# A change to a kernel

A Trainium2 kernel in Tile. Each change is traced through the code before it is run; then its result is given, and at the end why.

## The inputs

From the reference program:

~~~python
D_MODEL = 1024
BATCH = 1
SEQ = 256
DEPTH = 2
N_MIXERS = 2
N_NSA_LAYERS = (DEPTH + N_MIXERS - 1) // N_MIXERS
N_SSD_LAYERS = DEPTH // N_MIXERS
NSA_HEADS = 16
NSA_HEAD_DIM = 64
NSA_KV_GROUPS = 4
NSA_HEADS_PER_GROUP = NSA_HEADS // NSA_KV_GROUPS
COMP_BLOCK = 32
COMP_STRIDE = 16
COMP_HIDDEN = 256
SEL_BLOCK = 64
N_SELECT = 16
N_LOCAL_BLOCKS = 2
WINDOW = 512
N_BRANCHES = 3
WIN_Q_BLOCK = 128
SEL_Q_BLOCK = 16
NSA_Q_DIM = NSA_HEADS * NSA_HEAD_DIM
NSA_KV_DIM = NSA_KV_GROUPS * NSA_HEAD_DIM
NSA_PROJ_DIM = NSA_Q_DIM + 2 * N_BRANCHES * NSA_KV_DIM + NSA_HEADS * N_BRANCHES
SSD_EXPAND = 2
SSD_D_INNER = SSD_EXPAND * D_MODEL
SSD_HEAD_DIM = 64
SSD_HEADS = SSD_D_INNER // SSD_HEAD_DIM
SSD_GROUPS = 4
SSD_STATE = 128
SSD_CONV = 4
SSD_CHUNK = 128
SSD_CONV_DIM = SSD_D_INNER + 2 * SSD_GROUPS * SSD_STATE
SSD_PROJ_DIM = SSD_D_INNER + SSD_CONV_DIM + SSD_HEADS
FFN_HIDDEN = 2816
FFN_CONV = 3
RMS_EPS = 1e-6
NEG_INF = -1e30
SEL_FORCE = 1e9
DEPTH_2 = 1
CHUNK = 64
def setup_inputs(seed=0):
    out = dict(first_inputs(seed))
    for name, value in second_inputs(seed + 1).items():
        if name != "x":
            out[name + "_2"] = value
    return out
def setup_inputs(seed=0):
    import zlib
    import numpy as np
    out = dict(_drawn_inputs(seed))
    spreads = {}
    factors = {'ssd_conv_b': 2.93,
     'ssd_d': 3.053,
     'mem_norm_2': 35.19,
     'norm_pre_mix_2': 3.568,
     'norm_post_mix_2': 6.568,
     'norm_pre_ffn_2': 14.532,
     'norm_post_ffn_2': 91.483,
     'gdn_out_norm_2': 75.183}
    for name, (base, spread) in spreads.items():
        noise = np.random.default_rng([zlib.crc32(name.encode()), seed]).standard_normal(out[name].shape)
        drawn = base * np.exp(spread * noise) if base else spread * noise
        out[name] = __import__('jax').numpy.asarray(drawn.astype(out[name].dtype))
    for name, factor in factors.items():
        out[name] = (out[name] * factor).astype(out[name].dtype)
    return out
~~~

## The kernel

This version passes the check below. Parts that the changes do not touch are left out, as marked.

~~~python
from collections import deque
from contextlib import ExitStack, contextmanager
import numpy as np
import concourse.bass as bass
import concourse.bacc as bacc
import concourse.tile as tile
from concourse import mybir
F32 = mybir.dt.float32
F32R = mybir.dt.float32r
BF16 = mybir.dt.bfloat16
AF = mybir.ActivationFunctionType
ALU = mybir.AluOpType
AX = mybir.AxisListType
PSUM = bass.MemoryType.PSUM
P = 128
S = 256
D = 1024
KT = D // P
FFN = 2816
NPAIR = FFN // P
# ... lines 21 to 27 stand in the diff
URGENT = 2000
HOLD = 4
# ... lines 30 to 33 left out
BF = (1.7, 1.8, 2.5, 0.0, 1.5, 1.2, 1.5, 1.3, 1.2, 1.5, 2.5, 1.5, 1.5, 2.5, 1.5, 1.5, 1.5, 1.5)
# ... lines 35 to 37 left out
TAP = 9
# ... lines 39 to 97 left out
PARAM_COLS = {}
# ... lines 99 to 117 left out
    for layer in range(2):
# ... lines 119 to 148 left out
def _arrays(inp):
    def fm(x):
        return x[0].T.reshape(KT, P, S).transpose(1, 0, 2).reshape(P, KT * S)
    def heads_rows(w):
# ... lines 153 to 158 stand in the diff
    out["nsa_up"] = _up(np.concatenate([w[:, 1024:2560], q], 1))
    out["nsa_gate"] = _tail(w[:, 2560:].reshape(D, 2, 2, 4, 3).transpose(0, 4, 1, 3, 2).reshape(D, 48))
    out["nsa_w1"] = inp["nsa_cmp_w1"][0].reshape(2, 2, 8, P, 256).transpose(0, 1, 3, 2, 4).reshape(4, P, SLAB)
    out["nsa_w2"] = inp["nsa_cmp_w2"][0].reshape(2, 2, P, 64).transpose(2, 0, 1, 3).reshape(P, 256)
    out["nsa_out"] = _down(heads_rows(inp["nsa_w_out"][0]))
    for layer in range(2):
# ... lines 165 to 184 left out
    for _ in a:
        yield
        for _ in range(n):
# ... lines 188 to 193 left out
class X:
    def __init__(self):
        self.hi, self.lo = [], []
        self.r = self.rb = self.tail = None
class Net:
# ... lines 199 to 202 left out
        self.cp = pool("cp", 1)
        self.wp = pool("wp", W_BUFS)
        self.xp = pool("xp", 1)
        self.np_ = pool("np", 2)
# ... lines 207 to 212 left out
        self.hold = ()
        self.rest = False
        self.pool_lo = 0
        self.lead = 0
        self.before_pool = None
        self.last = self.squared = ()
        self.stage = 0
        self.paces = deque()
    def tail(self, what, n):
        full = [self.cp.tile([P, KT * 48], dt, tag=f"tail{i}", name=self.nm("tail")) for i, dt in enumerate((F32, F32R, F32R))]
        raw, hi, lo = [v[:, :KT * n].rearrange("p (k n) -> p k n", k=KT) for v in full]
        self.nc.sync.dma_start(full[0][:, :KT * n], self.ap[what])
        return raw, hi, lo, full[0]
    def nm(self, s):
        self.n += 1
        return f"{s}_{self.n}"
    def bank(self, kind="b"):
        if kind == "acc":
            return self.pa.tile([P, 512], F32, tag="acc", name=self.nm("acc"))
        return self.pb.tile([P, 512], F32, tag=kind, name=self.nm(kind))
# ... lines 233 to 235 left out
    def pc(self, name, i=0, n=1):
        o, first = PARAM_COLS[name] + i, PARAM_COLS["rest"]
        return self.par0[:, o:o + n] if o < first else self.par[:, o - first:o - first + n]
# ... lines 239 to 245 left out
        one = max(m, n) / 2400 + 0.002 if lhsT.dtype != F32 else 2 * max(m * 2, n * 2) / 2400 + 0.004
        self.pe += one
        self.nc.tensor.matmul(out, lhsT, rhs, start=start, stop=stop, skip_group_check=True)
    def tr(self, out, in_):
        self.pe += 0.107
        n = in_.shape[0]
        self.nc.tensor.transpose(out, in_, self.c("ident", n)[:, :n])
    def add(self, label, gen):
        self.q.append((label, gen))
    def fill(self, us):
        goal = self.pe + us
        while self.q and self.pe < goal:
            self._step()
# ... lines 259 to 270 left out
        before, self.lead = self.lead, lead
# ... lines 272 to 274 left out
    def run(self, gen):
        for _ in gen:
            pass
# ... lines 278 to 284 left out
    def split(self, src, hi, lo, lo_engine=None):
        self.nc.scalar.activation(hi, src, AF.Copy)
        return (lo_engine or self.nc.vector).tensor_sub(lo, src, hi.bitcast(F32))
    def raw(self, name, s):
        raw = self.wp.tile([P, SLAB], F32, tag="raw", name=self.nm("raw"), bufs=RAW_BUFS)
        self.nc.sync.dma_start(raw, self.ap[name][s])
        return raw
# ... lines 292 to 305 stand in the diff
                tail = self.tail(*tail)
        def prepare(k):
            sl = slice(k % 4 * S, k % 4 * S + 2 * S)
            for s in range(2):
                self.split(raws[s][:, k * S:k * S + 2 * S], *(w[:, sl] for w in ws[s][k // 4]))
            if k == 0 and tail is not None:
                self.split(*tail[:3])
        return ws, prepare, tail
    def pair(self):
        return [self.wp.tile([P, 1024], F32R, tag=f"w{e}", name=self.nm(f"w{e}")) for e in ("hi", "lo")]
    def halves(self, raw):
        hi, lo = self.pair()
        self.nlo += 1
        with self.after(*self.hold) as st:
            st.enter_context(self.tc.high_priority(offset=W_AHEAD))
            pool = self.pool_lo and self.nlo % self.pool_lo == 0
            if pool and self.before_pool is not None:
                st.enter_context(self.tc.issue_after(self.before_pool.ins))
            self.split(raw, hi, lo, self.nc.gpsimd if pool else None)
        return hi, lo
    def wk(self, w, k, cs):
        return [t.rearrange("p (k c) -> p k c", k=4)[:, k % 4, cs] for t in w[k // 4]]
    def mm3(self, ps, whi, wlo, xhi, xlo, start, stop):
        self.mm(ps, whi, xhi, start, False)
        self.mm(ps, whi, xlo, False, False)
        self.mm(ps, wlo, xhi, False, stop)
    def up(self, name, s, x, evac, tok=False):
        w = self.slab(name, s)
        ps = self.bank("u")
        for c in range(2):
            cs = slice(c * P, c * P + P)
            out = ps[:, c * S:c * S + S]
            for k in range(KT):
                if tok:
                    self.mm3(out, x.hi[k][:, cs], x.lo[k][:, cs], *self.wk(w, k, slice(0, S)), k == 0, k == KT - 1)
                else:
                    self.mm3(out, *self.wk(w, k, cs), x.hi[k], x.lo[k], k == 0, k == KT - 1)
# ... lines 343 to 358 stand in the diff
                    first and tt == 0, last and tt == 1)
    def rpow(self, ps, gain=1.0, eps=EPS, pool=None):
        nc = self.nc
        pool = pool or self.np_
        ms = pool.tile([P, 2], F32, tag="ms", name=self.nm("ms"))
        self.mean = nc.vector.tensor_scalar(ms, ps[:, :2], eps, None, op0=ALU.add)
        r = pool.tile([P, 2], F32, tag="rs", name=self.nm("rs"), bufs=3)
        self.before_pool = nc.gpsimd.tensor_tensor(r, ms, self.mhalf.to_broadcast([P, 2]), op=ALU.pow)
        if gain != 1.0:
# ... lines 368 to 374 stand in the diff
        pr = self.bank()
        for tt in range(2):
            self.mm(pr[:, tt * P:tt * P + P], r[:, tt:tt + 1].to_broadcast([P, P]), self.c("ident"))
        return pr
    @contextmanager
    def after(self, *instructions):
        with ExitStack() as st:
            for ins in instructions:
                st.enter_context(self.tc.issue_after(ins.ins))
            yield st
    @contextmanager
    def urgent(self):
# ... lines 387 to 453 stand in the diff
            if tail is not None:
                tail = self.tail(*tail)
# ... lines 456 to 486 stand in the diff
                if k == KT - 1:
                    self.hold += (pool,)
            return dve
        def products(k):
            for w, ps, tk in zip(ws, pss, tok):
                for c in range(2):
                    cs = slice(c * P, c * P + P)
                    out = ps[:, c * S:c * S + S]
                    first, last = k == 0 and c == 0, k == KT - 1 and c == 1
                    if tk:
                        self.mm3(out, x.hi[k][:, cs], x.lo[k][:, cs], *self.wk(w, k, slice(0, S)), first, last)
                    else:
                        self.mm3(out, *self.wk(w, k, cs), x.hi[k], x.lo[k], first, last)
# ... lines 500 to 512 left out
        with self.urgent():
            for k in range(KT if left is None else 0):
                first(k)
                if k % 2 == 0:
                    prepare(k)
                self.hold = second(k),
# ... lines 519 to 540 stand in the diff
        with self.urgent():
            nc.scalar.activation(x.rb, pr[:, :S], AF.Copy)
        self.hold = ()
        for e, ps in zip(evacs, pss):
# ... lines 545 to 548 left out
    def scaled(self, pool, ps, rb, tag="p", bufs=2):
# ... lines 550 to 553 left out
    def conv(self, u, p, w, i, taps, bias=None, pool=None):
# ... lines 555 to 563 left out
        for sh in range(1 if pool is None else 2, taps):
            nc.vector.scalar_tensor_tensor(u[:, sh:], p[:, :S - sh], col(taps - 1 - sh), u[:, sh:], op0=ALU.mult, op1=ALU.add)
    def silu2(self, out, u, th):
        self.nc.scalar.activation(th, u, AF.Tanh, scale=0.5)
# ... lines 568 to 570 left out
        t = lambda s: pool.tile([P, n], F32, tag=f"sp{s}", name=self.nm("sp" + s), bufs=1)
        ab, e, z, w, p, o = t("ab"), t("e"), t("z"), t("w"), t("p"), t("o")
        nc.vector.scalar_tensor_tensor(ab, x, -1.0, x, op0=ALU.mult, op1=ALU.max)
        nc.scalar.activation(e, ab, AF.Exp, scale=-1.0)
# ... lines 575 to 585 left out
    def start(self):
        nc = self.nc
# ... lines 588 to 600 stand in the diff
        self.ones_g = mk("ones_g", 1, 1.0 / (4 * 512))
        self.ones_1 = mk("ones_1", 1, 1.0)
        self.ones_h = self.cp.tile([P, 1], F32, tag="ones_h", name="ones_h")
        nc.scalar.activation(self.ones_h, self.ones[:, :1], AF.Copy, scale=1.0 / P)
        self.mhalf = mk("mhalf", 1, -0.5)
# ... lines 606 to 614 left out
        nc.vector.tensor_copy(self.sel8, self.c("sel8", 40))
    def _fill(self, name, n, v):
# ... lines 617 to 623 stand in the diff
            ys = {}
            def act(j):
                def evac(ps, x):
                    p = self.scaled(fp, ps, x.rb)
# ... lines 628 to 633 left out
                    sg, y, yhi, ylo = t("sg"), t("y"), t("yhi", F32R, 6), t("ylo", F32R, 6)
                    last = nc.scalar.activation(sg, ug, AF.Silu)
                    nc.vector.tensor_mul(y, uv, sg)
                    self.last = last, self.split(y, yhi, ylo)
                    ys[j] = (yhi, ylo)
# ... lines 639 to 656 stand in the diff
                    next(prepare, None)
                self.run(up(j, x))
                if j >= LAG:
# ... lines 660 to 668 stand in the diff
        mm = self.mm
        with self.tc.tile_pool(name="nsa", bufs=1) as ap:
            t = lambda s, shape, dt=F32, b=1: ap.tile(shape, dt, tag=s, name=self.nm(s), bufs=b)
# ... lines 672 to 678 left out
            def blocks(v):
                def evac(ps, x):
                    p = self.scaled(ap, ps, x.rb, "fp", 1)
                    for g in range(4):
                        e = slice(64 * (g % 2), 64 * (g % 2) + 64)
                        q = p[e, g // 2, :].rearrange("p (n m r) -> p r m n", n=16, m=8)
                        for r in range(2):
                            pos = self.pc(f"cpos{v}{r}", 0, 16)
                            for half in range(2):
                                hs = slice(8 * half, 8 * half + 8)
                                nc.vector.tensor_tensor(F[v][64 * r:64 * r + 64, hs, g, :15], q[:, r, :, half:half + 15],
                                                        pos[e, hs, None].to_broadcast([64, 8, 15]), op=ALU.add)
                return evac
# ... lines 692 to 701 left out
            def queries(s):
                def evac(ps, x):
                    for c in range(2):
# ... lines 705 to 711 stand in the diff
            eg, rn, r8 = t("eg", [P, 2, 48]), t("rn", [P, 2]), t("r8", [P, 2])
# ... lines 713 to 716 left out
            for tt in range(2):
                nc.scalar.activation(eg[:, tt], x.tail[:, 64 * tt:64 * tt + 48], AF.Exp, scale=rn[:, tt:tt + 1])
            nc.vector.tensor_scalar(eg, eg, 1.0, None, op0=ALU.add)
# ... lines 720 to 725 stand in the diff
            for gp in range(2):
                nc.vector.memset(kc[gp], 0.0)
# ... lines 728 to 809 left out
            def gather(gp, qt):
# ... lines 811 to 848 left out
                po3 = po.rearrange("p (h q) -> p h q", h=4)
                qs = slice(qt * P, qt * P + P)
                ohi, olo = os[gp]
# ... lines 852 to 868 stand in the diff
            each(0, 1)
# ... lines 870 to 876 left out
            out = project(0)
            for _ in range(NSA_OUT):
# ... lines 879 to 887 stand in the diff
        with self.tc.tile_pool(name="ssd", bufs=1) as sp:
            t = lambda s, shape, dt=F32, b=1: sp.tile(shape, dt, tag=s, name=self.nm(s), bufs=b)
            out = {}
            def convsilu(key, i, b=1):
                def evac(ps, x):
                    p = self.scaled(sp, ps, x.rb)
                    u, o = t("u", [P, 2, S], b=2), t(key if b == 1 else key[0], [P, 2, S], b=b)
                    for c in range(2):
                        self.conv(u[:, c], p[:, c], "scw", i + c, 4, "scb", self.np_.tile([P, S], F32, tag="sq", name=self.nm("tap"), bufs=3) if c < TAP else None)
                    self.silu2(o, u, p)
                    out[key] = o
                return evac
            def gate(key):
                def evac(ps, x):
                    u, o = self.scaled(sp, ps, x.rb), t("z", [P, 2, S], b=4)
                    self.silu2(o, u, t("u", [P, 2, S], b=2))
                    out[key] = o
                return evac
# ... lines 906 to 912 stand in the diff
                xd = t("xd", [P, 64])
                for tt in range(2):
                    nc.vector.scalar_tensor_tensor(xd[:, 32 * tt:32 * tt + 32], x.tail[:, 64 * tt:64 * tt + 32], x.r[:, tt:tt + 1],
                                                   self.pc("sdtb", 0, 32), op0=ALU.mult, op1=ALU.add)
# ... lines 917 to 945 left out
            def products(g):
                B, C = out[f"B{g // 2}"][:, g % 2], out[f"C{g // 2}"][:, g % 2]
                ps = self.bank()
                mm(ps[:, :S], B[:, :P], C)
                mm(ps[:, S:384], B[:, P:], C[:, P:])
                cbg = t("cb", [P, 3 * P], b=2)
                nc.scalar.activation(cbg[:, :S], ps[:, :S], AF.Copy, scale=0.25)
                nc.vector.scalar_tensor_tensor(cbg[:, S:], ps[:, S:384], 0.25, self.c("tri"), op0=ALU.mult, op1=ALU.mult)
# ... lines 954 to 967 stand in the diff
                for e in range(2):
# ... lines 969 to 1016 left out
            for g in range(4):
                xdt = t("xdt", [P, 2, 8, 64], b=2)
                if g == 0:
                    self.add("B1", up(2, x, convsilu("B1", 18)))
                cb[g] = products(g)
                if g < 3:
# ... lines 1023 to 1028 stand in the diff
                with self.tc.high_priority(offset=W_FIRST):
                    ws = [weights(g, 0)]
# ... lines 1031 to 1058 left out
                else:
                    self.fill(SE)
# ... lines 1061 to 1069 stand in the diff
        x = X()
        mt = t("memT", [P, KT, S])
        nc.sync.dma_start(mt, self.ap["memT"].rearrange("p (k s) -> p k s", k=KT))
        tot = t("msum", [P, S])
        def prepare():
# ... lines 1075 to 1108 left out
        up = lambda i: self.up("mem_kv", 2 * tokens + i, x, (values if tokens else keys)(i), tok=tokens)
        self.add("mem", chain(up(0), up(1)))
        return prepare()
    def gdn(self, left):
# ... lines 1113 to 1115 left out
        with self.tc.tile_pool(name="gdn", bufs=1) as gp:
            t = lambda s, shape, dt=F32, b=1: gp.tile(shape, dt, tag=s, name=self.nm(s), bufs=b)
            spare = lambda tag, b, shape=[P, S]: self.np_.tile(shape, F32, tag=tag, name=self.nm("g" + tag), bufs=b)
            kn, qn = t("kn", [P, 8, S]), t("qn", [P, 8, S])
            kg, rw, bv = t("kg", [P, 2, 8, P]), t("rw", [P, 2, 8, P]), {}
            def conv2(o, i):
                def evac(ps, x):
                    p, u = self.scaled(gp, ps, x.rb), t("u", [P, 2, S], b=2)
                    for c in range(2):
                        self.conv(u[:, c], p[:, c], "gcw", i + c, 4, pool=spare("sq", 3) if c < TAPG else None)
                    self.silu2(o() if callable(o) else o, u, p)
# ... lines 1127 to 1145 stand in the diff
                        mm(ps[:, tt * S:tt * S + S], qm[h][:, tt * P:tt * P + P], self.mk[:, h])
                    p3 = ps.rearrange("p (t m) -> p t m", t=2)
                    mx, den = t("mx", [P, 2], b=2), t("den", [P, 2], b=2)
                    nc.vector.tensor_reduce(mx, p3, axis=AX.X, op=ALU.max)
                    nc.vector.scalar_tensor_tensor(mx, mx, -1.0, rsc, op0=ALU.mult, op1=ALU.mult)
                    p = spare("psq", 2, [P, 512]).rearrange("p (t m) -> p t m", t=2)
                    for tt in range(2):
                        nc.scalar.activation(p[:, tt], p3[:, tt], AF.Exp, scale=rsc[:, tt:tt + 1], bias=mx[:, tt:tt + 1],
                                             accum_out=den[:, tt:tt + 1])
# ... lines 1155 to 1158 left out
                def turn(h):
                    pt = self.bank()
                    for k in range(2):
                        for tt in range(2):
                            self.tr(pt[:, k * S + tt * P:k * S + tt * P + P], ps_[h][:, tt, k * P:k * P + P])
                    pts_[h] = t("u", [P, 512], b=2)
                    nc.scalar.activation(pts_[h], pt, AF.Copy)
                def weigh(h):
# ... lines 1167 to 1175 stand in the diff
                    if h < 4:
                        scores(h)
                        yield
# ... lines 1179 to 1352 left out
            T, U = m("et"), m("U")
# ... lines 1354 to 1402 left out
            for tt in range(2):
                for hg in range(2):
                    self.pace()
                    ps = self.bank()
                    for i in range(4):
                        h = 4 * hg + i
# ... lines 1409 to 1414 stand in the diff
            self.need("b3")
            sts = t("et", [P, 2, 4, P])
            pos = {}
            def scan(hg):
                H = [4 * hg + i for i in range(4)]
                for i, h in enumerate(H):
                    po = pos[h] = self.bank("acc")
# ... lines 1422 to 1471 left out
            norm(0)
            scan(1)
# ... lines 1474 to 1503 stand in the diff
        net = Net(tc, ctx, ap, out)
        net.start()
        net.stage = STAGES.index(stages[0])
        left = None
        if "nsa" in stages:
            with net.ahead(LEAD_N):
# ... lines 1510 to 1522 stand in the diff
                        if f"ffn{i}" not in stages:
                            with tc.tile_pool(name="mem", bufs=1) as mp:
                                net.run(net.mem_kv(mp, kv, i == 1))
                                net.drain()
# ... lines 1527 to 1539 stand in the diff
def kernel(**inputs):
    from concourse.bass_utils import run_bass_kernel_spmd
    inp = {k: np.asarray(v) for k, v in inputs.items()}
    arrays = _arrays(inp)
# ... lines 1544 to 1547 stand in the diff
~~~

## The check

Each version is built for the chip and then run in the instruction-level simulator with its race detector on. The run must end, and the outputs must be finite and agree with the reference within bounds. A version can fail by a data race, a semaphore race, a deadlock, NaN or inf, wrong values, a read of memory that it has not written, or a refusal by the build. The simulator fills memory that was never written with NaN and refuses most reads of bytes that still belong to an earlier tile. Tile gives a tile its slot at its first write; tiles of one tag take their slots in the order in which the code first writes them, while other ready work may be reordered; a deadlock over slots is found when the kernel is built.

## Change 1, to the kernel above

~~~diff
--- before.py
+++ after.py
@@ -21,7 +21,7 @@
 EPS = 1e-6
 SLAB = 2048
 LAG = 4
-WARM = (3, 4, 16)
+WARM = (4, 8, 16)
 RAW_BUFS = 3
 W_BUFS = 5
 STAGES = ("nsa", "ffn0", "ssd", "ffn1", "gdn", "ffn2")
@@ -153,6 +153,10 @@
         return w.reshape(2, 2, 4, 64, -1).transpose(0, 2, 1, 3, 4).reshape(D, -1)
     out = {"consts": CONSTS, "consts16": _consts16(), "params": _pack_params(inp)}
     out["xT"] = fm(inp["x"])
+    out["xtok"] = inp["x"][0].reshape(2, P, D).transpose(1, 0, 2).reshape(P, 2 * D)
+    posts = [inp["norm_gains"][layer, s] for layer in range(2) for s in (1, 3)]
+    posts += [inp["norm_post_mix_2"][0], inp["norm_post_ffn_2"][0]]
+    out["post_gains"] = np.broadcast_to(np.stack(posts)[:, None, :], (len(posts), P, D))
     out["memT"] = fm(inp["mem_2"])
     w = inp["nsa_w_in"][0]
     q = heads_rows(w[:, :1024].T).T
@@ -292,14 +296,14 @@
     def slab(self, name, s):
         raw = self.raw(name, s)
         return [self.halves(raw[:, c * 1024:c * 1024 + 1024]) for c in range(2)]
-    def first_slabs(self, name, tail):
+    def first_slabs(self, name, tail, src):
         nc = self.nc
         raws = [self.wp.tile([P, SLAB], F32, tag="raw", name=self.nm("raw"), bufs=RAW_BUFS) for _ in range(2)]
         ws = [[self.pair() for _ in range(2)] for _ in range(2)]
         nc.sync.dma_start(self.par0, self.ap["params"][:, :self.par0.shape[1]])
         for k in range(0, KT, 2):
             sl = slice(k * S, k * S + 2 * S)
-            nc.sync.dma_start(self.hx[:, k:k + 2], self.ap["xT"][:, sl].rearrange("p (k s) -> p k s", k=2))
+            nc.sync.dma_start(src[k // 2], self.ap["xT"][:, sl].rearrange("p (k s) -> p k s", k=2))
             for s in range(2):
                 nc.sync.dma_start(raws[s][:, sl], self.ap[name][s][:, sl])
             if k == 0 and tail is not None:
@@ -343,16 +347,13 @@
                 if k % 2:
                     yield
         evac(ps, x)
-    def down(self, w, kk, accs, y, first, last, after=None):
-        whi, wlo = w[kk]
-        for o in range(KT):
-            cs = slice(o * P, o * P + P)
-            self.mm3(accs[o // 2][:, (o % 2) * S:(o % 2) * S + S], whi[:, cs], wlo[:, cs], *y,
-                     first and o % 2 == 0, last and o % 2 == 1)
-            if o % 2:
-                if after is not None:
-                    after(o // 2)
-                yield
+    def down(self, w, accs, y, first, last, tts=(0, 1)):
+        for tt in tts:
+            ts = slice(tt * P, tt * P + P)
+            for half in range(2):
+                cs = slice(512 * half, 512 * half + 512)
+                self.mm3(accs[2 * tt + half], y[0][:, ts], y[1][:, ts], w[0][:, cs], w[1][:, cs], first, last)
+                yield 2 * tt + half
     def stat(self, ps, sq, first, last, ones=None):
         for tt in range(2):
             self.mm(ps[:, tt:tt + 1], sq[:, tt * P:tt * P + P], self.ones_d if ones is None else ones,
@@ -368,7 +369,7 @@
             nc.vector.tensor_scalar(r, r, gain, None, op0=ALU.mult)
         return r
     def warm(self, n):
-        ps = self.bank() if n else None
+        ps = self.bank("u") if n else None
         for _ in range(n):
             self.mm(ps[:, :P], self.ones, self.ones)
     def rbank(self, r):
@@ -387,67 +388,53 @@
         E = mybir.EngineType
         with self.tc.manual_schedule(engines={E.Activation, E.DVE, E.Pool}), self.tc.high_priority(offset=URGENT):
             yield
-    def post(self, accs):
-        ps = [None]
-        sqs = []
-        def after(j):
-            if ps[0] is None:
-                ps[0] = self.bank()
-                sqs.append(self.np_.tile([P, S], F32, tag="psum", name=self.nm("psum"), bufs=1))
+    def gains(self, pool, tag="gains"):
+        self.gain_row = pool.tile([P, D], F32, tag=tag, name=self.nm("gains"))
+        self.nc.sync.dma_start(self.gain_row, self.ap["post_gains"][self.stage])
+    def leave(self, items, accs):
+        nc = self.nc
+        left = X()
+        left.r = self.np_.tile([P, 2], F32, tag="xr", name=self.nm("xr"))
+        ss, sh, ms, r = [self.np_.tile([P, n], F32, tag=f"post{i}", name=self.nm("post")) for i, n in enumerate((4, 2, 4, 2))]
+        for tt in range(2):
+            for n, (w, y) in enumerate(items):
+                last = n == len(items) - 1
+                for half in self.down(w, accs, y, False, last, (tt,)):
+                    if last:
+                        with self.urgent():
+                            junk = self.np_.tile([P, 512], F32, tag="psq", name=self.nm("psq"), bufs=2)
+                            self.squared = nc.scalar.activation(junk, accs[half], AF.Square, scale=1 / 32, accum_out=ss[:, half:half + 1])
+            one = slice(tt, tt + 1)
             with self.urgent():
-                if j == 3:
-                    for c in range(2):
-                        sqs.append(self.np_.tile([P, S], F32, tag="sq", name=self.nm("psq"), bufs=3))
-                        self.squared = self.nc.scalar.activation(sqs[-1], accs[j][:, c * S:c * S + S], AF.Square),
-                    return
-                sq = self.np_.tile([P, 512], F32, tag="psq", name=self.nm("psq"), bufs=2)
-                self.nc.scalar.activation(sq, accs[j], AF.Square)
-                if j == 0:
-                    self.nc.vector.tensor_add(sqs[0], sq[:, :S], sq[:, S:])
-                for c in range(2 if j else 0):
-                    self.summed = self.nc.vector.tensor_add(sqs[0], sqs[0], sq[:, c * S:c * S + S])
-        def finish():
-            for i in range(3):
-                self.stat(ps[0], sqs[(i + 1) % 3], i == 0, i == 2)
-            return ps[0]
-        return after, finish
-    def leave(self, accs, finish, gain):
-        nc = self.nc
-        t1 = [self.np_.tile([P, S], F32, tag="t1", name=self.nm("t1"), bufs=KT) for _ in range(KT)]
-        def gained(k):
-            nc.vector.tensor_scalar(t1[k], accs[k // 2][:, (k % 2) * S:(k % 2) * S + S], self.pc(gain, k), None, op0=ALU.mult)
-        with self.after(self.summed), self.urgent():
-            for k in range(5):
-                if k == 3:
-                    r = self.rpow(finish())
-                    self.squared += self.mean,
-                gained(k)
-        self.fill(BF[3 * self.stage + 2])
+                t1 = []
+                for half in range(2):
+                    t1.append(self.np_.tile([P, 512], F32, tag="t1", name=self.nm("t1"), bufs=4))
+                    nc.vector.tensor_tensor(t1[half], accs[2 * tt + half], self.gain_row[:, 512 * half:512 * half + 512], op=ALU.mult)
+                nc.vector.scalar_tensor_tensor(ms[:, one], ss[:, 2 * tt:2 * tt + 1], EPS, ss[:, 2 * tt + 1:2 * tt + 2], op0=ALU.add, op1=ALU.add)
+                nc.gpsimd.tensor_tensor(r[:, one], ms[:, one], self.mhalf, op=ALU.pow)
+                for half in range(2):
+                    h = self.h[tt][:, 512 * half:512 * half + 512]
+                    self.added = nc.vector.scalar_tensor_tensor(h, t1[half], r[:, one], h, op0=ALU.mult, op1=ALU.add)
+                    if self.stage == len(STAGES) - 1:
+                        nc.sync.dma_start(self.out[:, D * tt + 512 * half:D * tt + 512 * half + 512], h)
+            def stat(one=one, tt=tt):
+                junk = self.np_.tile([P, D], BF16, tag="psq", name=self.nm("psq"), bufs=2)
+                nc.scalar.activation(junk, self.h[tt], AF.Square, scale=1 / 32, accum_out=sh[:, one])
+                nc.vector.tensor_scalar(ms[:, 2 + tt:3 + tt], sh[:, one], EPS, None, op0=ALU.add)
+                self.before_pool = nc.gpsimd.tensor_tensor(left.r[:, one], ms[:, 2 + tt:3 + tt], self.mhalf, op=ALU.pow)
+            left.stat = stat
+        if self.stage < len(STAGES) - 1:
+            self.fill(BF[3 * self.stage + 2])
         self.covered = len(self.q) > 0
-        self.warm(WARM[0])
-        rb = self.rbank(r)
         self.drain()
-        if not self.covered:
-            self.warm(WARM[1])
         self.stage += 1
-        return t1, rb, gained
-    def add_h(self, k, left):
-        t1, rb, gained = left
-        nc = self.nc
-        mul = lambda j: nc.vector.tensor_tensor(t1[j], t1[j], rb[:, :S], op=ALU.mult)
-        if k == 0:
-            mul(0)
-        if k < KT - 1:
-            mul(k + 1)
-        (nc.gpsimd if k % 2 else nc.vector).tensor_add(self.h[k], self.h[k], t1[k])
-        if 5 <= k + 4 < KT:
-            gained(k + 4)
+        return left
     def enter(self, left, src, gain, name, evacs, tail=None, tok=(False, False), then=None):
         nc = self.nc
         x = X()
         self.nlo = 0
         if left is None:
-            ws, prepare, tail = self.first_slabs(name, tail)
+            ws, prepare, tail = self.first_slabs(name, tail, src)
             self.start_rest()
             self.warm(WARM[2])
         else:
@@ -456,31 +443,38 @@
                 self.split(*tail[:3])
             raws = [self.raw(name, s) for s in range(2)]
             ws = [[], []]
-            for c in range(2):
-                for s in range(2):
-                    last = c * s == 1
-                    if last:
-                        self.hold = self.squared
-                    self.pool_lo = last
-                    with self.urgent() if last and not self.covered else ExitStack():
-                        ws[s].append(self.halves(raws[s][:, c * 1024:c * 1024 + 1024]))
             self.hold = ()
             self.pool_lo = 0
+            quarter = lambda c, s: ws[s].append(self.halves(raws[s][:, c * 1024:c * 1024 + 1024]))
+            for c, s in ((0, 0), (0, 1), (1, 0)):
+                quarter(c, s)
         pss = [self.bank("acc") for _ in range(2)]
-        st = self.bank()
+        if left is None:
+            st = self.bank()
         sqs = []
+        turned = {}
+        def turn(k, tt):
+            if k // 2 not in turned:
+                turned[k // 2] = self.bank()
+            o = k % 2 * S + tt * P
+            self.tr(turned[k // 2][:, o:o + P], self.h[tt][:, k * P:k * P + P])
+        def feature(k):
+            h, l = [self.xp.tile([P, S], F32R, tag=f"x{e}{k}", name=self.nm(f"x{e}")) for e in ("hi", "lo")]
+            x.hi.append(h)
+            x.lo.append(l)
+            ps = turned[k // 2][:, k % 2 * S:k % 2 * S + S]
+            act = nc.scalar.activation(h, ps, AF.Copy, scale=self.pc(gain, k))
+            return act, nc.vector.scalar_tensor_tensor(l, ps, self.pc(gain, k), h.bitcast(F32), op0=ALU.mult, op1=ALU.subtract)
         def first(k):
-            if left is not None:
-                self.add_h(k, left)
             h = self.xp.tile([P, S], F32R, tag=f"xhi{k}", name=self.nm("xhi"))
             x.hi.append(h)
-            return nc.scalar.activation(h, src[k], AF.Copy, scale=self.pc(gain, k))
+            return nc.scalar.activation(h, src[k // 2][:, k % 2], AF.Copy, scale=self.pc(gain, k))
         def second(k):
             l = self.xp.tile([P, S], F32R, tag=f"xlo{k}", name=self.nm("xlo"))
             x.lo.append(l)
-            dve = nc.vector.scalar_tensor_tensor(l, src[k], self.pc(gain, k), x.hi[k].bitcast(F32), op0=ALU.mult, op1=ALU.subtract)
+            dve = nc.vector.scalar_tensor_tensor(l, src[k // 2][:, k % 2], self.pc(gain, k), x.hi[k].bitcast(F32), op0=ALU.mult, op1=ALU.subtract)
             sq = self.np_.tile([P, S], F32, tag="sq" if k else "sqs", name=self.nm("sq"), bufs=3 if k else 1)
-            nc.scalar.activation(sq, src[k], AF.Square)
+            nc.scalar.activation(sq, src[k // 2][:, k % 2], AF.Square)
             sqs.append(sq)
             if k:
                 pool = nc.gpsimd.tensor_add(sqs[0], sqs[0], sq)
@@ -519,22 +513,37 @@
                 products(k)
                 if TAIL_IN and tail is not None:
                     next(rest)
-            for k in range(0 if left is None else KT + 1):
-                if k < KT:
-                    act = first(k)
-                if k:
-                    dve = second(k - 1)
-                    products(k - 1)
+        if left is not None:
+            for k in range(4):
+                turn(k, 0)
+            if not self.covered:
+                self.warm(WARM[1])
+            for k in range(4):
+                turn(k, 1)
+        with self.urgent():
+            for k in range(0 if left is None else KT):
+                new = feature(k)
+                if k == 1:
+                    quarter(1, 1)
+                if k == 3:
+                    left.stat()
+                products(k)
+                if k in (1, 3):
+                    for j in range(4):
+                        turn(k + 3 + j % 2, j // 2)
                 if k == HOLD:
-                    self.hold = act, dve
+                    self.hold = new
         if tail is not None:
             self.add("tail", rest)
         if then is not None:
             then(x)
         self.fill(BF[3 * self.stage])
-        self.stat(st, sqs[0], True, True)
-        with self.urgent():
-            x.r = self.rpow(st)
+        if left is None:
+            self.stat(st, sqs[0], True, True)
+            with self.urgent():
+                x.r = self.rpow(st)
+        else:
+            x.r = left.r
         self.fill(BF[3 * self.stage + 1])
         pr = self.rbank(x.r)
         x.rb = self.np_.tile([P, S], F32, tag="rb", name=self.nm("rb"))
@@ -588,13 +597,13 @@
         n = PARAM_COLS["rest"]
         self.par0 = self.cp.tile([P, n], F32, tag="par0", name="par0")
         self.par = self.cp.tile([P, self.ap["params"].shape[1] - n], F32, tag="par", name="par")
-        hx = self.cp.tile([P, KT, S], F32, tag="h", name="h")
+        h = self.cp.tile([P, 2, D], F32, tag="h", name="h")
         self.cst = self.cp.tile([P, CONSTS.shape[1]], F32, tag="cst", name="cst")
         self.c16 = self.cp.tile([P, 3 * P], BF16, tag="c16", name="c16")
         self.sel32 = self.cp.tile([64, 32], F32R, tag="sel32", name="sel32")
         self.sel8 = self.cp.tile([40, 8], F32R, tag="sel8", name="sel8")
-        self.hx = hx
-        self.h = [hx[:, k, :] for k in range(KT)]
+        self.hfull = h
+        self.h = [h[:, tt] for tt in range(2)]
         mk = lambda name, n, v: self._fill(name, n, v)
         self.ones = mk("ones", P, 1.0)
         self.ones_d = mk("ones_d", 1, 1.0 / D)
@@ -617,7 +626,7 @@
         t = self.cp.tile([P, n], F32, tag=name, name=name)
         self.nc.vector.memset(t, v)
         return t
-    def ffn(self, i, conv, left, gain_pre, gain_post, mem=None):
+    def ffn(self, i, conv, left, gain_pre, mem=None):
         nc = self.nc
         with self.tc.tile_pool(name=f"ffn{i}", bufs=3) as fp:
             t = lambda s, dt=F32, b=2: fp.tile([P, S], dt, tag=s, name=self.nm(s), bufs=b)
@@ -639,18 +648,20 @@
                 return evac
             up = lambda j, x: self.up(f"ffn_up{i}", j, x, act(j))
             wd, accs = [None], []
-            def down(j, after=None):
+            def down(j):
                 if j == 0:
                     accs.extend(self.bank("acc") for _ in range(4))
                 if j % 2 == 0:
                     wd[0] = self.slab(f"ffn_down{i}", j // 2)
-                self.run(self.down(wd[0], j % 2, accs, ys.pop(j), j == 0, j == NPAIR - 1, after))
-            x = self.enter(left, self.h, gain_pre, f"ffn_up{i}", [act(0), act(1)], then=lambda x: self.add("up2", up(2, x)))
+                if j < NPAIR - 2:
+                    self.run(self.down(wd[0][j % 2], accs, ys.pop(j), j == 0, False))
+            x = self.enter(left, None, gain_pre, f"ffn_up{i}", [act(0), act(1)], then=lambda x: self.add("up2", up(2, x)))
             self.pool_lo = POOL_LO
             self.need("up2")
             for j in range(3, NPAIR):
                 if j == POOL_TO:
                     self.pool_lo = 0
+                    self.gains(fp)
                     if mem is not None:
                         prepare = self.mem_kv(fp, mem, i == 1)
                 if j >= POOL_TO and mem is not None:
@@ -660,9 +671,7 @@
                     down(j - LAG)
             for j in range(NPAIR - LAG, NPAIR - 1):
                 down(j)
-            after, finish = self.post(accs)
-            down(NPAIR - 1, after)
-            return self.leave(accs, finish, gain_post)
+            return self.leave([(wd[0][j % 2], ys.pop(j)) for j in (NPAIR - 2, NPAIR - 1)], accs)
     def nsa(self, left):
         nc = self.nc
         self.paces = deque(NF)
@@ -705,7 +714,8 @@
                         nc.scalar.activation(qT[2 * s + c], ps[:, c * S:c * S + S], AF.Copy)
                 return evac
             up = lambda s, x, e, **k: self.up("nsa_up", s, x, e, **k)
-            x = self.enter(left, self.h, "gain00", "nsa_up", [blocks(0), blocks(1)], ("nsa_gate", 48),
+            hx = [t("p1", [P, 2, S], b=8) for _ in range(KT // 2)]
+            x = self.enter(left, hx, "gain00", "nsa_up", [blocks(0), blocks(1)], ("nsa_gate", 48),
                            then=lambda x: self.add("k0", up(2, x, keys(0))))
             nc.sync.dma_start(w2, self.ap["nsa_w2"].rearrange("p (v j d) -> p v j d", v=2, j=2))
             self.need("k0")
@@ -720,6 +730,7 @@
             self.run(up(3, x, values(0), tok=True))
             self.run(up(4, x, keys(1)))
             self.run(up(5, x, values(1), tok=True))
+            nc.sync.dma_start(self.hfull, self.ap["xtok"].rearrange("p (t d) -> p t d", t=2))
             hid = t("hid", [P, 2, 2, 4, 16])
             kc = [t(f"kc{gp}", [P, 32]) for gp in range(2)]
             vc = t("vc", [16, 4, 64])
@@ -852,17 +863,17 @@
                 nc.scalar.activation(ohi[:, :, qs], po3, AF.Copy)
                 nc.vector.tensor_sub(olo[:, :, qs], po3, ohi.bitcast(F32)[:, :, qs])
             accs = []
-            def project(gp, after=None):
+            y = lambda gp, k: (os[gp][0][:, k, :], os[gp][1][:, k, :])
+            def project(gp, n=2):
                 if not accs:
                     accs.extend(self.bank("acc") for _ in range(4))
-                for s in range(2):
+                for s in range(n):
                     w = self.slab("nsa_out", gp * 2 + s)
                     for kk in range(2):
-                        k = 2 * s + kk
-                        yield from self.down(w, kk, accs, (os[gp][0][:, k, :], os[gp][1][:, k, :]), gp + k == 0, gp + k == 4,
-                                             after if k == 3 else None)
+                        yield from self.down(w[kk], accs, y(gp, 2 * s + kk), gp + s + kk == 0, False)
             each = lambda gp, qt: [(scores(gp, qt, hh, e), self.pace()) for hh in range(4) for e in range(2)]
             compressed(0)
+            self.gains(ap, "F0")
             self.add("q3", up(9, x, queries(3)))
             each(0, 0)
             self.add("g00", gather(0, 0))
@@ -879,9 +890,9 @@
                 next(out)
             self.add("g11", between(gather(1, 1), out, 1))
             self.drain()
-            after, finish = self.post(accs)
-            self.run(project(1, after))
-            return self.leave(accs, finish, "gain01")
+            self.run(project(1, 1))
+            w = self.slab("nsa_out", 3)
+            return self.leave([(w[kk], y(1, 2 + kk)) for kk in range(2)], accs)
     def ssd(self, left):
         nc = self.nc
         mm = self.mm
@@ -906,7 +917,7 @@
             up = lambda s, x, e: self.up("ssd_up", s, x, e)
             xs = lambda g, s, x: up(4 + 2 * g + s, x, convsilu(f"x{g}{s}", 4 * g + 2 * s, 4))
             zs = lambda g, s, x: up(12 + 2 * g + s, x, gate(f"z{g}{s}"))
-            x = self.enter(left, self.h, "gain10", "ssd_up", [convsilu("B0", 16), convsilu("C0", 20)], ("ssd_dt", 32),
+            x = self.enter(left, None, "gain10", "ssd_up", [convsilu("B0", 16), convsilu("C0", 20)], ("ssd_dt", 32),
                            then=lambda x: (setattr(self, "pool_lo", POOL_E), self.add("z00", zs(0, 0, x))))
             self.pool_lo = POOL_P
             with self.tc.high_priority(offset=URGENT // 2):
@@ -954,14 +965,13 @@
                 return cbg
             cb = {}
             accs, ys = [], {}
-            def project(g, after=None):
+            def project(g, n=2):
                 if not accs:
                     accs.extend(self.bank("acc") for _ in range(4))
-                for s in range(2):
+                for s in range(n):
                     w = self.slab("ssd_out", 2 * g + s)
                     for kk in range(2):
-                        k = 2 * s + kk
-                        yield from self.down(w, kk, accs, ys[g][k], g + k == 0, g + k == 6, after if g + k == 6 else None)
+                        yield from self.down(w[kk], accs, ys[g][2 * s + kk], g + s + kk == 0, False)
             def weights(g, i):
                 ee = t("ee", [P, 2, 3 * P], b=2)
                 pr = self.bank()
@@ -1023,6 +1033,7 @@
                     for s in range(2):
                         self.add(f"x{g + 1}{s}", xs(g + 1, s, x))
                 if g == 1:
+                    self.gains(sp)
                     self.add("C1", up(3, x, convsilu("C1", 22)))
                 for s in range(g == 0, 2):
                     self.add(f"z{g}{s}", zs(g, s, x))
@@ -1061,9 +1072,9 @@
                     normed(g)
                     self.drain()
             self.pool_lo = 0
-            after, fin = self.post(accs)
-            self.run(project(3, after))
-            return self.leave(accs, fin, "gain11")
+            self.run(project(3, 1))
+            w = self.slab("ssd_out", 7)
+            return self.leave([(w[kk], ys[3][2 + kk]) for kk in range(2)], accs)
     def mem_kv(self, mp, kv, tokens):
         nc = self.nc
         t = lambda s, shape, dt=F32, b=1: mp.tile(shape, dt, tag=s, name=self.nm(s), bufs=b)
@@ -1127,19 +1138,20 @@
                 return evac
             up = lambda s, x, e: self.up("gdn_up", s, x, e)
             two = lambda a, s: a[:, 2 * s:2 * s + 2]
-            x = self.enter(left, self.h, "norm_pre_mix_2", "gdn_up", [conv2(two(kn, 0), 8), conv2(two(kn, 1), 10)], ("gdn_ab", 16),
+            x = self.enter(left, None, "norm_pre_mix_2", "gdn_up", [conv2(two(kn, 0), 8), conv2(two(kn, 1), 10)], ("gdn_ab", 16),
                            then=lambda x: (setattr(self, "pool_lo", POOL_E), self.add("k2", up(2, x, conv2(two(kn, 2), 12)))))
             self.pool_lo = POOL_PG
             self.need("k2")
             qm, ymem, zs = {}, [], []
             def q_mem(s):
                 def evac(ps, x):
+                    both = spare("t1", 4, [P, 2, S])
                     for c in range(2):
-                        qm[2 * s + c] = spare("t1", KT)
+                        qm[2 * s + c] = both[:, c]
                         nc.scalar.activation(qm[2 * s + c], ps[:, c * S:c * S + S], AF.Copy)
                 return evac
             def attention():
-                ps_, pts_ = {}, {}
+                ps_, pts_, yy = {}, {}, [None]
                 def scores(h):
                     ps = self.bank("u" if LATE else "acc")
                     for tt in range(2):
@@ -1167,9 +1179,10 @@
                     po = self.bank()
                     for k in range(2):
                         mm(po[:, :S], self.mv[:, k, h * P:h * P + P], pts_[h][:, k * S:k * S + S], k == 0, k == 1)
-                    yy = spare("t1", KT)
-                    nc.scalar.activation(yy, po[:, :S], AF.Copy)
-                    ymem.append(yy)
+                    if h % 2 == 0:
+                        yy[0] = spare("t1", 4, [P, 2, S])
+                    ymem.append(yy[0][:, h % 2])
+                    nc.scalar.activation(ymem[h], po[:, :S], AF.Copy)
                 rsc = t("rsc", [P, 2])
                 nc.vector.tensor_scalar(rsc, x.r, 128 ** -0.5, None, op0=ALU.mult)
                 for h in range(4 + 2 * ATT):
@@ -1409,6 +1422,7 @@
                         mm(ps[:, i * P:i * P + P], rw[:, tt, h], ub[:, 8 * tt + h])
                     nc.scalar.activation(nw[:, 8 * tt + 4 * hg:8 * tt + 4 * hg + 4], ps.rearrange("p (h d) -> p h d", h=4),
                                          AF.Copy, scale=-1.0)
+            self.gains(gp, "el")
             z = [up(12 + s, x, z_slab(s)) for s in range(4)]
             self.add("z1", chain(z[0], z[1]))
             self.add("z3", between(attention(), chain(z[2], z[3]), 3) if LATE else chain(z[2], z[3]))
@@ -1474,30 +1488,26 @@
             self.drain()
             accs = []
             order = [8, 9, 10, 11, 0, 1, 2, 3, 4, 5, 6, 7]
-            def project(ks, after=None):
+            def prepared(k):
+                if k % 2 == 0:
+                    wd[0] = self.slab("gdn_out", k // 2)
+                hi = self.xp.tile([P, S], F32R, tag=f"xhi{k % KT}", name=self.nm("yhi"))
+                lo = self.xp.tile([P, S], F32R, tag=f"xlo{k % KT}", name=self.nm("ylo"))
+                self.split(ymem[k - 8] if k >= 8 else zs[0][:, k], hi, lo)
+                return wd[0][k % 2], (hi, lo)
+            def project(ks):
                 for k in ks:
-                    if k % 2 == 0:
-                        wd[0] = self.slab("gdn_out", k // 2)
-                    hi = self.xp.tile([P, S], F32R, tag=f"xhi{k % KT}", name=self.nm("yhi"))
-                    lo = self.xp.tile([P, S], F32R, tag=f"xlo{k % KT}", name=self.nm("ylo"))
-                    self.split(ymem[k - 8] if k >= 8 else zs[0][:, k], hi, lo)
+                    w, y = prepared(k)
                     if not accs:
                         accs.extend(self.bank("acc") for _ in range(4))
-                    yield from self.down(wd[0], k % 2, accs, (hi, lo), k == 8, k == 7, after if k == 7 else None)
+                    yield from self.down(w, accs, y, k == 8, False)
             wd = [None]
             self.add("out", project(order[:8]))
             norm(1)
             self.drain()
-            self.run(project(order[8:-1]))
+            self.run(project(order[8:-2]))
             self.pool_lo = 0
-            after, fin = self.post(accs)
-            self.run(project(order[-1:], after))
-            return self.leave(accs, fin, "norm_post_mix_2")
-    def finish(self, left):
-        for k in range(KT):
-            if left is not None:
-                self.add_h(k, left)
-            self.nc.sync.dma_start(self.out[:, k * S:k * S + S], self.h[k])
+            return self.leave([prepared(k) for k in order[-2:]], accs)
 def build(tc, ap, out, stages):
     with ExitStack() as ctx:
         ctx.enter_context(tc.manual_schedule(engines={mybir.EngineType.PE}))
@@ -1510,13 +1520,13 @@
                 left = net.nsa(left)
         with tc.tile_pool(name="kv0", bufs=1) as kv0:
             if "ffn0" in stages:
-                left = net.ffn(0, True, left, "gain02", "gain03", kv0)
+                left = net.ffn(0, True, left, "gain02", kv0)
             if "ssd" in stages:
                 with net.ahead(LEAD_S):
                     left = net.ssd(left)
             with tc.tile_pool(name="kv1", bufs=1) as kv1:
                 if "ffn1" in stages:
-                    left = net.ffn(1, True, left, "gain12", "gain13", kv1)
+                    left = net.ffn(1, True, left, "gain12", kv1)
                 if "gdn" in stages:
                     net.start_rest()
                     for i, kv in enumerate((kv0, kv1)):
@@ -1527,13 +1537,12 @@
                     with net.ahead(LEAD_G):
                         left = net.gdn(left)
         if "ffn2" in stages:
-            left = net.ffn(2, False, left, "norm_pre_ffn_2", "norm_post_ffn_2")
-        net.finish(left)
+            net.ffn(2, False, left, "norm_pre_ffn_2")
 def make(arrays, stages=STAGES):
     nc = bacc.Bacc("TRN2", target_bir_lowering=False, num_devices=1)
     ap = {k: nc.dram_tensor(f"in_{k}_dram", a.shape, mybir.dt.from_np(a.dtype), kind="ExternalInput").ap()
           for k, a in arrays.items()}
-    out = nc.dram_tensor("out_0_dram", (P, KT * S), F32, kind="ExternalOutput").ap()
+    out = nc.dram_tensor("out_0_dram", (P, 2 * D), F32, kind="ExternalOutput").ap()
     with tile.TileContext(nc) as tc:
         build(tc, ap, out, stages)
     return nc
@@ -1544,4 +1553,4 @@
     nc = make(arrays)
     r = run_bass_kernel_spmd(nc, [{f"in_{k}_dram": a for k, a in arrays.items()}], core_ids=[0])
     got = r.results[0]["out_0_dram"]
-    return np.ascontiguousarray(got.reshape(P, KT, S).transpose(2, 1, 0).reshape(1, S, D))
+    return np.ascontiguousarray(got.reshape(P, 2, D).transpose(1, 0, 2).reshape(1, S, D))
~~~

### Trace

**Step 1. The hunks.**
- `WARM` becomes (4, 8, 16): only dummy matmul counts.
- `_arrays`: adds `xtok` [P, 2048] and `post_gains` [6, P, 1024].
- `first_slabs`: x lands in `src[k // 2]`, no longer in the h tile.
- `down`: y becomes the stationary operand and the weights the moving one; each acc bank holds 128 tokens × 512 features.
- `warm`: takes a "u" bank.
- `post`, old `leave`, `add_h`: removed. `gains` and a new `leave` arrive, with tags xr, post0..3, psq, t1.
- `enter`: transposes of `self.h[tt]` into "b" banks, `feature`, `left.stat()`, and `x.r = left.r`.
- `start`: h is [P, 2, D].
- ffn, nsa, ssd, gdn: two last items go to `leave`; gains load earlier; q_mem and ymem tiles are paired as [P, 2, S].
- `finish` removed; output DMAs sit in `leave`; the host reshapes (P, 2, D).

**Step 2. Gain rows.** Does row `self.stage` match the stage? `posts` is layer 0 s=1, layer 0 s=3, layer 1 s=1, layer 1 s=3, mix_2, ffn_2. Stages 0..5 are nsa, ffn0, ssd, ffn1, gdn, ffn2, and `self.stage += 1` follows each use. Row 2 is the ssd post gain, row 5 ffn2. They agree, and each row is broadcast over 128 partitions, the token axis of the new layout.

**Step 3. First x.** `hx` is four tiles [P, 2, S]. At k=0 the DMA fills `src[0]`, at k=6 `src[3]`. `first(5)` reads `src[2][:, 1]`, written by the k=4 DMA. `self.hfull` is written later from `xtok`, as [P, 2, 1024], before `leave` reads `self.h[tt]`. Both halves have a writer.

**Step 4. `down` and its banks.** The output is `accs[2 * tt + half]`, 512 fp32, exactly 2 KiB. `y[0][:, ts]` is 128 × 128 and `w[0][:, cs]` is 128 × 512, so the product is tokens by features. In ffn, j=0 passes first=True and each of four banks gets one start. Middle j=10 accumulates. j=20 only loads the slab, since `if j < NPAIR - 2` is false, and the range ends at 20. `leave` receives `wd[0][0], ys[20]` and `wd[0][1], ys[21]`. One group per bank means the clearing of bits in a whole bank × quadrant described by the Trainium skill's PSUM page hurts no second group. In nsa the first is `gp + s + kk == 0`; the tail is slab 3 with k=2, 3. ssd gives slab 7. gdn runs order[8:10], then `prepared` 6 and 7 share slab 3. Counts close.

**Step 5. Post-norm arithmetic.** For tt=0 the last item yields 0 and 1, so `ss[:, 0:1]` and `ss[:, 1:2]` are written by squares scaled by 1/32, giving sums over 1024. `ms[:, 0:1]` is ss0 + EPS + ss1, then pow −0.5 into `r[:, 0:1]`. For tt=1 the indices are 2, 3 and column 1. `h = t1 * r + h` uses `r[:, one]` as a per-partition scalar, right for token rows. The GpSimd operands `r`, `ms`, `mhalf` are all in SBUF.

**Step 6. Transposes in `enter`.** `turn(0..3, 0)` opens `turned[0]` and `turned[1]`, `turn(0..3, 1)` fills their other halves. `feature(0)` and `feature(1)` read `turned[0]`; at k=1 the loop turns 4, 5, 4, 5 with tt 0, 0, 1, 1 into `turned[2]`. At k=3 it turns 6, 7 likewise. Columns `k % 2 * S + tt * P` cover 0..511. A third "b" bank is asked for only after the readers of the first are written in program order. The number of "b" slots stands in left-out lines. Each VectorE op there has only one PSUM tensor, `ps`.

**Step 7. Who writes `left.r`?** In `leave`, `left.r` is a fresh [P, 2] tile with tag xr. The later reads in `enter` are `x.r = left.r`, then `self.rbank(x.r)`, which loops tt over 0 and 1 and multiplies `r[:, tt:tt + 1].to_broadcast([P, P])`. So both columns are needed. The printed code has one writer: `nc.gpsimd.tensor_tensor(left.r[:, one], ms[:, 2 + tt:3 + tt], self.mhalf, op=ALU.pow)`, inside `def stat(one=one, tt=tt)`.
- Trip tt=0: `stat` is defined with one=0:1, tt=0, and `left.stat = stat` stores it. No call is made.
- Trip tt=1: a new `stat` is defined with one=1:2, tt=1, and `left.stat = stat` replaces the first.
- In `enter`, `if k == 3: left.stat()` happens once. It writes `sh[:, 1:2]`, `ms[:, 3:4]` and `left.r[:, 1:2]`.

Is there a direct call for tt=0 elsewhere? The assignment stands at loop level without a condition, the whole body of `leave` is shown, and `enter` has only the k=3 call. The defaults bind only one token half per function, so the surviving function cannot cover column 0.

**Step 8. Following column 0.** The first `leave` is nsa's, so xr gets its first slot and nothing filled it before. ffn0's `enter` then reaches `pr = self.rbank(x.r)`. At tt=0 the matmul's stationary operand is 128 copies of `left.r[:, 0:1]`, bytes no instruction wrote. They hold the simulator's NaN; if the read were let through, then, multiplied with the identity, whose zeros do not remove NaN, `pr[:, :128]` would be NaN entirely, then `x.rb`, then the first 128 tokens of every branch. Tile's dependency tracking can order only writes that exist, and none exists here. No schedule avoids this read.

**Step 9. Remaining places.** `gains(fp)` inherits bufs=3 of the ffn pool, 4 KiB a slot; the pool total cannot be formed from the printed lines. t1 is 4 × 2 KiB in place of 8 × 1 KiB, and psq junk [P, D] in BF16 is 2 KiB, as before. `q_mem` takes two t1 tiles and `weigh` two more, four in all, matching bufs=4 provided their readers end before the next use in `leave`: `prepared` for k≥8 splits all ymem earlier. The output layout `D * tt + 512 * half` matches the host reshape. `self.mean` and `self.summed` have no remaining user; `self.hold` is reset to ().

**Step 10. Weighing.** The layout rewrite holds in its indices. One fault is certain: the pre-norm statistic of token half 0 is never computed, and `rbank` reads `left.r[:, 0:1]` unwritten at the entry of ffn0. An SBUF refusal at build would come earlier, but nothing printed establishes it. NaN downstream is the consequence of the unwritten read, which is met first. The forecast is a failure by a read of memory that was never written, with a report as NaN the nearest alternative.

Verdict before the run: it reads memory that it has not written, or goes out of bounds (chance of passing: 4 in 100).

### Result

The version read memory that it had not written, or went out of bounds.

~~~text
RuntimeError: Attempt to read data for sbuf tensor xr_369_1890 (id: 295) accessed memory that's uninitialized
~~~

## Trying a fix

Step 7 already found this fault. The message's tensor `xr_369_1890` has the tag `xr` of `left.r`, whose column 0 lost its writer when `left.stat = stat` replaced the first function. A repair must have both columns written before `rbank` reads them; running both functions does this. The existing call at `k == 3` serves, and adds nothing to the `leave` of the last stage.

~~~diff
--- before.py
+++ after.py
@@ -396,4 +396,5 @@
         left = X()
         left.r = self.np_.tile([P, 2], F32, tag="xr", name=self.nm("xr"))
+        left.stats = []
         ss, sh, ms, r = [self.np_.tile([P, n], F32, tag=f"post{i}", name=self.nm("post")) for i, n in enumerate((4, 2, 4, 2))]
         for tt in range(2):
@@ -423,5 +424,5 @@
                 nc.vector.tensor_scalar(ms[:, 2 + tt:3 + tt], sh[:, one], EPS, None, op0=ALU.add)
                 self.before_pool = nc.gpsimd.tensor_tensor(left.r[:, one], ms[:, 2 + tt:3 + tt], self.mhalf, op=ALU.pow)
-            left.stat = stat
+            left.stats.append(stat)
         if self.stage < len(STAGES) - 1:
             self.fill(BF[3 * self.stage + 2])
@@ -527,5 +528,6 @@
                     quarter(1, 1)
                 if k == 3:
-                    left.stat()
+                    for stat in left.stats:
+                        stat()
                 products(k)
                 if k in (1, 3):
~~~

Both columns of `sh`, of `ms[:, 2:4]` and of `left.r` are now written before `rbank` reads them. The added `junk` tile makes two at `k == 3`, in a tag with two slots and no later reader, so no tile is held and no slot cycle appears. Space does not grow. The remaining risk is a second fault that the early stop hid, perhaps in the gain tiles or in left-out lines of the later stages. A pass is likely. Chance of passing: 82 in 100.

The patched version passed the check.

The run confirms that with both functions kept in `left.stats`, nothing unwritten is read, and no hidden fault stopped the check; the patched version was not run on a chip. It cures the fault, since column 0 now gets its own statistic. In the code, the last write of `self.h[0]` stands before the second trip of `leave`, while its statistic stands at `k == 3` in the next `enter`. A call at the end of trip 0, skipped in the last stage, is another place.

## Why change 1 failed

The rule is the check's, confirmed by the message: bytes must be written before a matmul such as `rbank`'s reads them. Before the change, `x.r = self.rpow(st)` protected these lines: `stat` looped over both values of `tt`, and one `tensor_tensor` wrote the whole `[P, 2]` tile.

A chip would be harmed too (not run): at every entry after the first the code computes no pre-norm factor for tokens 0 to 127, so leftover SBUF bytes would scale them.

The trace in hindsight. Step 7 decided it, by running both trips of the `tt` loop and counting one call to `left.stat()` for two columns. Step 8 carried that to `rbank`, the likely first reader. Step 6 left the number of "b" slots open and step 9 the ffn pool total, both resting on left-out lines; the patched version passes with those lines unchanged, so under the check neither is a build or slot fault. The trace named no second fault, and the run showed none.

To carry over. When a whole-tile statistic is split into per-half deferred functions stored under one attribute inside a loop, count the calls that run against the columns read later, and find the writer of each column.
